# A change to a kernel

A Trainium2 kernel in Tile for eight cores. Each change is traced through the code before it is run; then its result is given, and at the end why.

## The inputs

From the reference program:

~~~python
D_MODEL = 1024
BATCH = 1
SEQ = 256
DEPTH = 2
GRID_W = 64
CTX_LEN = 256
D_FF = 2816
MIX_W = D_MODEL
A_W = MIX_W // 2
B_W = MIX_W - A_W
GMLP_GROUPS = 4
GMLP_CH = A_W // GMLP_GROUPS
GMLP_CHUNK = 128
HGRN_HEADS = 4
HGRN_K = B_W // HGRN_HEADS
HGRN_V = B_W // HGRN_HEADS
HGRN_CHUNK = 64
IN_W = 2 * A_W + 5 * B_W
N_MOD = 9
EPS = 1e-6
POS_THETA = 10000.0
kernel_name = "hybrid_gmlp_hgrn2_diffusion_trunk"
_first_inputs = setup_float32
_narrow_inputs = setup_float32
~~~

The reference program's inputs, by name, type and shape, before any split over the cores:

~~~text
x: bfloat16 [1, 256, 1024]
c: bfloat16 [1, 1024]
ctx: bfloat16 [1, 256, 1024]
c_ctx: bfloat16 [1024]
w_ada: bfloat16 [2, 1024, 9216]
b_ada: bfloat16 [2, 9216]
norm_ffn1_g: bfloat16 [2, 1024]
norm_mix_g: bfloat16 [2, 1024]
norm_ffn2_g: bfloat16 [2, 1024]
ffn1_w1: bfloat16 [2, 1024, 2816]
ffn1_w3: bfloat16 [2, 1024, 2816]
ffn1_w2: bfloat16 [2, 2816, 1024]
ffn2_w1: bfloat16 [2, 1024, 2816]
ffn2_w3: bfloat16 [2, 1024, 2816]
ffn2_w2: bfloat16 [2, 2816, 1024]
w_in: bfloat16 [2, 1024, 3584]
w_out: bfloat16 [2, 1024, 1024]
gmlp_ws: bfloat16 [2, 4, 128, 128]
gmlp_bs: bfloat16 [2, 4, 128]
gmlp_norm_g: bfloat16 [2, 512]
hgrn_lb_fwd: bfloat16 [2, 512]
hgrn_lb_bwd: bfloat16 [2, 512]
hgrn_norm_g: bfloat16 [2, 512]
norm_final_g: bfloat16 [1024]
~~~

## The kernel

This version passes the check below.

~~~python
import numpy as np
import ml_dtypes
import concourse.bass as bass
from concourse import mybir
BF = mybir.dt.bfloat16
F16 = mybir.dt.float16
F32 = mybir.dt.float32
ACT = mybir.ActivationFunctionType
ALU = mybir.AluOpType
GROUPS = [list(range(8))]
ALL = ("core_a", "core_b", "hbm")
QUAD = ("core_a", "core_b")
D = 1024
FF = 352
LEVELS = [64, 32, 16, 8, 4, 2, 1]
CLAMP = -40.0
RP = 258
MP = 130
LAT, CTX = 0, 1
ORDER = """
C.g L.g W.3 C.u0 A.late A.B0 C.u1 C.u2 C.d C.e
L.u0 L.u1 C.s L.u2 C.g C.b0 L.d L.e
C.zt C.zf L.s C.st C.hg L.g C.su L.b0 W.2 C.sc0 L.zt C.sc1 L.zf C.po C.sp L.st A.C0 L.hg L.su C.si W.3 L.sc0 L.sc1 C.wo L.po C.g L.sp W.3 L.si
C.u0 C.u1 L.wo L.g C.u2 A.A1 C.d C.e
L.u0 L.u1 C.s L.u2 A.B1 C.g L.d L.e
C.u0 C.u1 L.s C.u2 L.g C.b1 C.d C.e
L.u0 L.u1 C.s L.u2 C.g L.b1 L.d L.e
C.zt W.3 L.s C.st C.su L.g A.C1 W.6 L.zt L.zf W.6 L.st L.hg L.su W.6 L.sc0 W.3 L.sc1 W.3 L.po L.sp W.2 L.si W.12 L.wo W.4
L.g W.8 L.u0 L.u1 L.u2 L.d L.e W.8 L.s
"""
def input_shard_spec():
    s3 = (None, None, ALL)
    return {
        "x": s3,
        "ctx": s3,
        "norm_ffn1_g": (None, ALL),
        "norm_mix_g": (None, ALL),
        "norm_ffn2_g": (None, ALL),
        "ffn1_w1": s3,
        "ffn1_w3": s3,
        "ffn1_w2": (None, ALL, None),
        "ffn2_w1": s3,
        "ffn2_w3": s3,
        "ffn2_w2": (None, ALL, None),
        "w_out": s3,
        "gmlp_ws": (None, QUAD, None, None),
        "gmlp_bs": (None, QUAD, None),
        "gmlp_norm_g": (None, QUAD),
        "hgrn_lb_fwd": (None, QUAD),
        "hgrn_lb_bwd": (None, QUAD),
        "hgrn_norm_g": (None, QUAD),
        "norm_final_g": (ALL,),
    }
def _tables():
    n = 128
    idx = np.arange(n)
    cf = np.zeros((n, 8, n), np.float16)
    cb = np.zeros((n, 8, n), np.float16)
    mask = np.zeros((n, 2, 512), np.float32)
    for l, m in enumerate(LEVELS):
        for t in range(n):
            a = t // (2 * m) * 2 * m
            mid = a + m
            if t < mid:
                cf[t + 1:mid, l, t] = 1
                cb[t:mid, l, t] = 1
            else:
                cf[mid:t + 1, l, t] = 1
                cb[mid:t, l, t] = 1
        jf = jb = 0
        for b in range(n // (2 * m)):
            a = b * 2 * m
            for o in range(m):
                mask[a:a + m, 0, l * 64 + b * m + o] = 1
                mask[a + m:a + 2 * m, 1, l * 64 + b * m + o] = 1
    for t in range(n):
        cf[:t + 1, 7, t] = 1
        cb[t:, 7, t] = 1
    for j in range(64):
        mask[j, 0, 448 + j] = 1
        mask[64 + j, 1, 448 + j] = 1
    cef = (idx[:, None] > idx[None, :]).astype(np.float16)
    ceb = (idx[:, None] < idx[None, :]).astype(np.float16)
    t16 = np.concatenate([cf.reshape(n, -1), cb.reshape(n, -1), cef, ceb], axis=1)
    tbf = mask.reshape(n, -1).astype(ml_dtypes.bfloat16)
    ident = np.eye(n, dtype=ml_dtypes.bfloat16)
    rows = np.repeat(np.arange(4), 64).astype(np.float32)
    cols = np.tile(np.arange(64), 4).astype(np.float32)
    q = D // 4
    freq = (10000.0 ** (-np.arange(q, dtype=np.float32) / q)).astype(np.float32)
    ar = rows[:, None] * freq[None]
    ac = cols[:, None] * freq[None]
    pos = np.concatenate([np.sin(ar), np.cos(ar), np.sin(ac), np.cos(ac)], axis=-1)
    pos = np.ascontiguousarray(pos.T.astype(np.float32))
    flags = np.zeros((8, 128, 2), np.float32)
    for r in range(8):
        flags[r, :, 0] = r % 2
        flags[r, :, 1] = 1 - r % 2
    return t16, tbf, ident, pos, flags
ISSUE = {}
class K:
    def __init__(self, tc, ins, out):
        self.tc, self.nc, self.ins, self.out = tc, tc.nc, ins, out
        self.last_pe = None
    def t(self, shape, dt, name, bufs=None, tag=None):
        kw = {} if bufs is None else {"bufs": bufs}
        return self.sb.tile(shape, dt, name=name, tag=tag or name, **kw)
    def ps(self, tag, shape=(128, 512), dt=F32):
        return self.pp[tag].tile(list(shape), dt, name=tag, tag=tag)
    def pe(self, inst):
        if self.last_pe is not None:
            self.tc.add_manual_dep(
                inst.ins, self.last_pe,
                mybir.DependencyInfo(mybir.DependencyClass.NoSync, mybir.DependencyReason.DATA),
                reason="PE order")
        self.last_pe = inst.ins.name
        return inst
    def mm(self, *a, **kw):
        return self.pe(self.nc.tensor.matmul(*a, **kw))
    def tr(self, *a, **kw):
        return self.pe(self.nc.tensor.transpose(*a, **kw))
    def sigma(self, out, z, tmp, np_=128, ln_out=None):
        a = self.nc.scalar.activation
        a(tmp, z, ACT.Exp, scale=-1.0)
        ln_out = tmp if ln_out is None else ln_out
        a(ln_out, tmp, ACT.Ln, bias=self.one[:np_])
        a(out, ln_out, ACT.Exp, scale=-1.0)
    def rsqrt(self, out, in_, n, np_=128):
        a = self.nc.scalar.activation
        a(out, in_, ACT.Ln, scale=1.0 / n, bias=self.eps[:np_])
        a(out, out, ACT.Exp, scale=-0.5)
    def exchange(self, name, parts):
        with self.tc.collective(replica_groups=GROUPS, shared_outs=[p[0] for p in parts],
                                sems=len(parts), stream=name) as cc:
            incs = []
            for sem, (dst, src, kind, pat) in zip(cc.sems, parts):
                incs.append(cc.remote_dma_broadcast_einops(dst, src, remote_sem=sem, **{kind: pat}))
            for sem, inc, p in zip(cc.sems, incs, parts):
                cc.wait_inc(sem, inc, acquire=[p[0]])
    def setup(self):
        nc, ins = self.nc, self.ins
        t16, tbf, ident, pos, flags = _tables()
        d_t16 = nc.inline_tensor(t16, name="tab16")
        d_tbf = nc.inline_tensor(tbf, name="tabbf")
        d_id = nc.inline_tensor(ident, name="tabid")
        d_pos = nc.inline_tensor(pos, name="tabpos")
        d_fl = nc.inline_tensor(flags, name="tabflags")
        self.wq = []
        self.wA, self.wB, self.wC, self.w13, self.w2, self.win, self.wo = {}, {}, {}, {}, {}, {}, {}
        rowsA = self.t([32, 128], BF, "rowsA")
        nc.sync.dma_start(rowsA[0:8, :], ins["c"].rearrange("o (k p) -> (o k) p", p=128))
        nc.sync.dma_start(rowsA[8:16, :], ins["c_ctx"].rearrange("(k p) -> k p", p=128))
        xrow = {}
        for s, nm in ((CTX, "ctx"), (LAT, "x")):
            xr = self.t([128, 2, 128], BF, f"xrow{s}")
            nc.sync.dma_start(xr[:], ins[nm].rearrange("o (a p) f -> p (o a) f", p=128))
            xrow[s] = xr
        self.load_w13(0, 1, (0,), nc.scalar)
        self.ident = self.t([128, 128], BF, "ident")
        nc.scalar.dma_start(self.ident[:], d_id[:, :])
        nc.scalar.dma_start(rowsA[16:18, :], ins["norm_ffn1_g"][:, :])
        nc.scalar.preload_act_table_set("natural_log_exp_and_others")
        pid = nc.partition_id()
        self.pid = pid
        self.head = nc.s_assert_within(pid >> 1, 0, 3)
        self.partner = nc.s_assert_within(pid + 1 - (pid & 1) * 2, 0, 7)
        self.one = self.t([128, 1], F32, "one")
        nc.vector.memset(self.one[:], 1.0)
        self.eps = self.t([128, 1], F32, "eps")
        nc.vector.memset(self.eps[:], 1e-6)
        self.ones_bf = self.t([128, 128], BF, "ones_bf")
        nc.vector.memset(self.ones_bf[:], 1.0)
        self.ones_f16 = self.t([128, 1], F16, "ones_f16")
        nc.vector.memset(self.ones_f16[:], 1.0)
        self.load_ada(0, "A")
        nc.scalar.dma_start(rowsA[18:20, :], self.bias_rows(0, "A"))
        post = self.t([128, 256], F32, "post", None, "a")
        nc.sync.dma_start(post[:], d_pos[bass.ds(pid * 128, 128), :])
        self.load_w13(0, 1, (4,))
        rowsB = self.t([32, 128], BF, "rowsB")
        self.bcol = {(0, "A"): (0, 18)}
        r = 0
        for l, part, n in ((0, "B", 3), (0, "C", 4), (1, "A", 2), (1, "B", 3), (1, "C", 4)):
            nc.sync.dma_start(rowsB[r:r + n, :], self.bias_rows(l, part))
            self.bcol[l, part] = (1, r)
            r += n
        self.gpos = {}
        for nm in ("mix", "ffn2", "gmlp", "hgrn"):
            src = ins[f"norm_{nm}_g" if nm in ("mix", "ffn2") else f"{nm}_norm_g"]
            nc.sync.dma_start(rowsB[r:r + 2, :], src[:, :])
            self.gpos[nm] = r
            r += 2
        nc.sync.dma_start(rowsB[r:r + 1, :], ins["norm_final_g"].rearrange("(o f) -> o f", o=1))
        self.gfcol = r
        nb = r + 1
        self.load_ada(0, "B")
        self.load_w2(0, 1)
        fl = self.t([128, 2], F32, "flags")
        nc.sync.dma_start(fl[:], d_fl[bass.ds(pid, 1), :, :].rearrange("o p f -> p (o f)"))
        self.phi, self.nphi = fl[:, 0:1], fl[:, 1:2]
        lbraw = self.t([128, 2, 2, 128], BF, "lbraw")
        for d, nm in enumerate(("hgrn_lb_fwd", "hgrn_lb_bwd")):
            nc.gpsimd.dma_start(lbraw[:, d], ins[nm][:, :].partition_broadcast(128))
        self.bs = self.t([128, 2, 128], BF, "bs")
        nc.gpsimd.dma_start(self.bs[:], ins["gmlp_bs"].rearrange("l o t -> (l o) t").partition_broadcast(128))
        self.load_win(0)
        self.tab16 = self.t([128, 2304], F16, "tab16")
        self.wdma(self.tab16[:], d_t16[:, :])
        self.tabbf = self.t([128, 1024], BF, "tabbf")
        self.wdma(self.tabbf[:], d_tbf[:, :])
        wsr = self.t([128, 2, 128], BF, "wsr")
        nc.sync.dma_start(wsr[:], ins["gmlp_ws"].rearrange("l o t s -> t (l o) s"))
        self.load_ada(0, "C")
        self.load_wo(0)
        self.load_w13(0, 2)
        self.load_w2(0, 2)
        self.load_ada(1, "A")
        self.load_w13(1, 1)
        self.load_ada(1, "B")
        self.load_w2(1, 1)
        self.load_win(1)
        self.load_ada(1, "C")
        self.load_wo(1)
        self.load_w13(1, 2)
        self.load_w2(1, 2)
        self.x = {}
        for s in (LAT, CTX):
            px = self.ps("sm", (128, 1024), BF)
            for a in range(2):
                self.tr(px[:, a * 128:(a + 1) * 128], xrow[s][:, a, :], self.ident[:])
            xt = self.t([128, 256], F32, f"x{s}", 2)
            if s == LAT:
                nc.vector.tensor_tensor(xt[:], px[:, :256], post[:], op=ALU.add)
            else:
                nc.vector.tensor_copy(xt[:], px[:, :256])
            self.x[s] = xt
        self.junk = self.t([128, 512], BF, "junk")
        nc.vector.memset(self.junk[:], 1.0)
        zc = self.t([16, 128], F32, "c_z")
        nc.vector.tensor_scalar(zc[:], rowsA[0:16, :], CLAMP, None, op0=ALU.max)
        tm = self.t([16, 128], F32, "c_t")
        sg = self.t([16, 128], F32, "c_s")
        self.sigma(sg[:], zc[:], tm[:], 16)
        scr = self.t([16, 128], BF, "c_o")
        nc.vector.tensor_tensor(scr[:], rowsA[0:16, :], sg[:], op=ALU.mult)
        pt = self.ps("sm", (128, 512), BF)
        self.tr(pt[:, :16], scr[:], self.ident[0:16, 0:16])
        self.sc = self.t([128, 8, 2], BF, "sc")
        nc.vector.tensor_copy(self.sc[:], pt[:, 0:16].rearrange("p (s k) -> p k s", s=2))
        pt = self.ps("sm", (128, 512), BF)
        self.tr(pt[:, :20], rowsA[0:20, :], self.ident[0:20, 0:20])
        colsA = self.t([128, 20], F32, "colsA")
        nc.vector.tensor_copy(colsA[:], pt[:, :20])
        self.mods = {}
        self.bcols = {0: colsA}
        self.do_ada(0, "A")
        self.mb = {}
        self.lateargs = (rowsB, nb, lbraw, wsr)
    def late_setup(self):
        nc = self.nc
        rowsB, nb, lbraw, wsr = self.lateargs
        pt = self.ps("sm", (128, 512), BF)
        self.tr(pt[:, :nb], rowsB[0:nb, :], self.ident[0:nb, 0:nb])
        colsB = self.t([128, 32], F32, "colsB")
        nc.vector.tensor_copy(colsB[:, :nb], pt[:, :nb])
        self.bcols[1] = colsB
        self.half8 = self.t([8, 2, 128], BF, "half8")
        for h, f in enumerate((self.nphi, self.phi)):
            nc.vector.tensor_scalar(self.half8[:, h], self.ones_bf[0:8, :], f[0:8], None, op0=ALU.mult)
        z = self.t([128, 2, 128], F32, "lb_z", None, "zf")
        nc.vector.tensor_tensor(z[:], lbraw[:, :, 1, :], lbraw[:, :, 0, :], op=ALU.subtract)
        nc.vector.tensor_scalar(z[:], z[:], CLAMP, None, op0=ALU.max)
        tm2 = self.t([128, 2, 128], F32, "lb_t", None, "lt")
        self.lb = self.t([128, 2, 128], F32, "lb")
        self.sigma(self.lb[:], z[:], tm2[:])
        self.omlb = self.t([128, 2, 128], F32, "omlb")
        nc.vector.tensor_scalar(self.omlb[:], self.lb[:], -1.0, 1.0, op0=ALU.mult, op1=ALU.add)
        self.wsT = self.t([128, 2, 128], BF, "wsT")
        for l in range(2):
            p = self.ps("sm", (128, 1024), BF)
            self.tr(p[:, :128], wsr[:, l, :], self.ident[:])
            nc.vector.tensor_copy(self.wsT[:, l, :], p[:, :128])
    def wdma(self, out, in_):
        ins = self.nc.sync.dma_start(out, in_).ins
        if len(self.wq) >= 3:
            self.tc.add_manual_dep(
                ins, self.wq[-3].name,
                mybir.DependencyInfo(mybir.DependencyClass.Sync, mybir.DependencyReason.DATA),
                reason="weight loads in turn")
        self.wq.append(ins)
    def bias_rows(self, l, part):
        b, pid = self.ins["b_ada"], self.pid
        if part == "A":
            return b[l].rearrange("(j f) -> j f", f=1024)[0:2, bass.ds(pid * 128, 128)]
        n, base = {"B": (384, 2048), "C": (512, 5120)}[part]
        return b[l, bass.ds(pid * n + base, n)].rearrange("(j p) -> j p", p=128)
    def gcol(self, which, l):
        if which == "ffn1":
            return self.bcols[0][:, 16 + l:17 + l]
        c = self.gpos[which] + l
        return self.bcols[1][:, c:c + 1]
    def load_ada(self, l, part):
        src, pid = self.ins["w_ada"][l], self.pid
        if part == "A":
            w = self.t([128, 8, 256], BF, "wA")
            for j in (1, 0):
                self.wdma(w[:, :, j * 128:(j + 1) * 128],
                          src[:, bass.ds(pid * 128 + j * 1024, 128)].rearrange("(k p) c -> p k c", p=128))
            self.wA[l] = w
            return
        n, base = {"B": (384, 2048), "C": (512, 5120)}[part]
        w = self.t([128, 8, n], BF, f"w{part}")
        for k in range(0, 8, 4):
            self.wdma(w[:, k:k + 4],
                      src[k * 128:(k + 4) * 128, bass.ds(pid * n + base, n)].rearrange("(k p) c -> p k c", p=128))
        (self.wB if part == "B" else self.wC)[l] = w
    def load_w13(self, l, f, ks=(0, 4), eng=None):
        if 0 in ks:
            self.w13[l, f] = self.t([128, 8, 2 * FF], BF, f"w13_{f}")
        w = self.w13[l, f]
        for k in ks:
            for h, nm in enumerate((f"ffn{f}_w1", f"ffn{f}_w3")):
                dst = w[:, k:k + 4, h * FF:(h + 1) * FF]
                src = self.ins[nm][l, k * 128:(k + 4) * 128, :].rearrange("(k p) c -> p k c", p=128)
                if eng is None:
                    self.wdma(dst, src)
                else:
                    eng.dma_start(dst, src)
    def load_w2(self, l, f):
        w2 = self.t([128, 3, 1024], BF, f"w2_{f}")
        src = self.ins[f"ffn{f}_w2"]
        self.wdma(w2[:, 0:2, :], src[l, 0:256, :].rearrange("(k p) c -> p k c", p=128))
        self.wdma(w2[:96, 2, :], src[l, 256:352, :])
        self.w2[l, f] = w2
    def load_win(self, l):
        w = self.t([128, 8, 896], BF, "win")
        for j, blk in enumerate((3, 4, 5, 1, 0, 2, 6)):
            self.wdma(
                w[:, :, j * 128:(j + 1) * 128],
                self.ins["w_in"][l, :, bass.ds(self.head * 128 + blk * 512, 128)].rearrange(
                    "(k p) c -> p k c", p=128))
        self.win[l] = w
    def load_wo(self, l):
        w = self.t([128, 8, 128], BF, "wo")
        self.wdma(w[:], self.ins["w_out"][l].rearrange("(k p) c -> p k c", p=128))
        self.wo[l] = w
    def do_ada(self, l, part):
        nc = self.nc
        w, n = {"A": (self.wA, 2), "B": (self.wB, 3), "C": (self.wC, 4)}[part]
        w = w[l]
        bi, off = self.bcol[l, part]
        p = self.ps("sm")
        for j in range(n):
            for k in range(8):
                self.mm(p[:, 2 * j:2 * j + 2], w[:, k, j * 128:(j + 1) * 128], self.sc[:, k, :],
                                 start=(k == 0), stop=(k == 7))
        m = self.t([128, n, 2], F32, f"msend{part}{l}")
        nc.vector.tensor_tensor(m[:], p[:, :2 * n].rearrange("p (j s) -> p j s", s=2),
                                self.bcols[bi][:, off:off + n].unsqueeze(2).broadcast_to([128, n, 2]), op=ALU.add)
        if part == "A":
            self.mods[l, part] = (None, m)
            return
        g = self.t([128, 8 * n, 2], F32, f"mods{part}{l}")
        self.exchange("mods", [(g[:].rearrange("p (r j) s -> p r (j s)", r=8), m[:].rearrange("p j s -> p (j s)"),
                                "repeat", "R p f -> S p R f")])
        own = self.t([128, n, 2], F32, f"own{part}{l}")
        nc.vector.tensor_copy(
            own[:], g[:].rearrange("p (m k) s -> p m k s", k=8)[:, :, bass.ds(self.pid, 1), :].rearrange(
                "p m o s -> p (m o) s"))
        self.mods[l, part] = (g, own)
    def mod_part(self, l, j):
        part, base = ("A", 0) if j < 2 else (("B", 2) if j < 5 else ("C", 5))
        return self.mods[l, part], j - base
    def mod_own(self, l, j, s):
        (g, own), jj = self.mod_part(l, j)
        return own[:, jj, s:s + 1]
    def mod_all(self, l, j, s):
        (g, own), jj = self.mod_part(l, j)
        return g[:, jj * 8:(jj + 1) * 8, s:s + 1]
    def sq_row(self, s):
        nc = self.nc
        sq = self.t([128, 256], BF, "sq")
        nc.scalar.activation(sq[:], self.x[s][:], ACT.Square)
        p = self.ps("sm")
        self.mm(p[0:1, :256], self.ones_bf[:, 0:1], sq[:], start=True, stop=True)
        row = self.t([1, 2, 256], BF, f"row{s}")
        nc.vector.tensor_copy(row[:, 0], p[0:1, :256])
        nc.vector.tensor_tensor(row[:, 1], p[0:1, :256], row[:, 0], op=ALU.subtract)
        return row
    def gscale(self, l, site, s):
        nc = self.nc
        gs = self.t([128, 1], F32, f"gs{s}", 2)
        j = {"ffn1": 1, "mix": 4, "ffn2": 7}[site]
        nc.vector.scalar_tensor_tensor(gs[:], self.mod_own(l, j, s), 1.0, self.gcol(site, l), op0=ALU.add, op1=ALU.mult)
        return gs
    def gather_ffn(self, l, site, s):
        nc = self.nc
        shift = {"ffn1": 0, "ffn2": 6}[site]
        xs = self.t([128, 257], BF, f"xs{s}")
        with self.tc.high_priority():
            gs = self.gscale(l, site, s)
            nc.vector.tensor_copy(xs[:, 256:257], self.mod_own(l, shift, s))
            nc.vector.tensor_scalar(xs[:, 0:256], self.x[s][:], gs[:], None, op0=ALU.mult)
            row = self.sq_row(s)
            rv = self.t([128, 8, RP], BF, f"xg{s}")
            rows = self.t([8, 2, 256], BF, f"rows{s}")
            self.exchange(f"s{s}", [
                (rv[:, :, 0:257], xs[:], "repeat", "R p f -> S p R f"),
                (rows[:].rearrange("p a f -> p (a f)"), row[:].rearrange("p a f -> p (a f)"), "repeat", "R p f -> S (R p) f"),
            ])
        return rv, rows
    def ffn(self, l, f, s):
        nc = self.nc
        site = f"ffn{f}"
        rv, rows = self.gather_ffn(l, site, s)
        yield "g"
        w, w2 = self.w13[l, f], self.w2[l, f]
        hid = self.t([128, 3, 256], BF, f"hid{s}")
        for j in range(3):
            m = 128 if j < 2 else 96
            pa = []
            for h in range(2):
                p = self.ps("mm")
                for k in range(8):
                    c0 = h * FF + j * 128
                    self.mm(p[:m, :257], w[:, k, c0:c0 + m], rv[:, k, 0:257], start=(k == 0), stop=(k == 7))
                pa.append(p)
            p1, p3 = pa
            if j == 0:
                with self.tc.high_priority():
                    pr = self.ps("sm")
                    for a in range(2):
                        self.mm(pr[:, :256], self.ones_bf[0:8, :], rows[:, a], start=(a == 0), stop=(a == 1))
                    r = self.t([128, 256], F32, f"rbc{s}")
                    self.rsqrt(r[:], pr[:, :256], D)
            y1 = self.t([128, 256], BF, "y1_", 3)
            nc.vector.tensor_tensor(y1[:m], p1[:m, :256], r[:m], op=ALU.mult)
            zc = self.t([128, 256], BF, "zc_", 3)
            nc.vector.tensor_scalar(zc[:m], y1[:m], p1[:m, 256:257], CLAMP, op0=ALU.add, op1=ALU.max)
            tm = self.t([128, 256], F32, "tm_", 3)
            sg = self.t([128, 256], BF, "sg_", 3)
            self.sigma(sg[:m], zc[:m], tm[:m], m)
            y3 = self.t([128, 256], BF, "y3_", 3)
            nc.vector.tensor_tensor(y3[:m], p3[:m, :256], r[:m], op=ALU.mult)
            w3 = self.t([128, 256], BF, "w3_", 3)
            nc.vector.scalar_tensor_tensor(w3[:m], y3[:m], p3[:m, 256:257], zc[:m], op0=ALU.add, op1=ALU.mult)
            nc.vector.tensor_tensor(hid[:m, j, :], w3[:m], sg[:m], op=ALU.mult)
            yield f"u{j}"
        snd = self.t([128, 8, 256], BF, f"asend{s}")
        pd = [self.ps("mm") for o in range(4)]
        def down(o, i, js):
            c0 = (2 * o + i) * 128
            for j in js:
                m = 128 if j < 2 else 96
                self.mm(pd[o][:, i * 256:(i + 1) * 256], w2[:m, j, c0:c0 + 128], hid[:m, j, :],
                        start=(j == 0), stop=(j == 2))
        for o in range(4):
            down(o, 0, (0, 1))
        for o in range(4):
            down(o, 0, (2,))
            down(o, 1, (0, 1, 2))
            dst = snd[:, 2 * o:2 * o + 2, :].rearrange("p a b -> p (a b)")
            if o % 2 == 0:
                nc.scalar.copy(dst, pd[o][:])
            else:
                nc.vector.tensor_copy(dst, pd[o][:])
            if o == 1:
                yield "d"
        rcv = self.t([128, 8, 256], BF, f"arecv{s}", 2, f"rcv{s}")
        self.exchange(f"s{s}", [(rcv[:], snd[:], "rearrange", "R p S f -> S p R f")])
        yield "e"
        gate = {1: 2, 2: 8}[f]
        with self.tc.high_priority():
            gh = self.t([128, 1], F32, f"gh{s}", 2)
            nc.vector.tensor_scalar(gh[:], self.mod_own(l, gate, s), 0.5, None, op0=ALU.mult)
            p = self.ps("mm")
            for k in range(8):
                self.mm(p[:, :256], self.ident[:], rcv[:, k, :], start=(k == 0), stop=(k == 7))
            self.update(s, p[:, :256], gh[:])
        yield "s"
    def update(self, s, psum, col):
        xn = self.t([128, 256], F32, f"x{s}", 2)
        self.nc.vector.scalar_tensor_tensor(xn[:], psum, col, self.x[s][:], op0=ALU.mult, op1=ALU.add)
        self.x[s] = xn
    def mixer_bias(self, l, s):
        nc = self.nc
        sh = self.t([128, 8, 1], BF, f"shb{s}")
        nc.vector.tensor_copy(sh[:], self.mod_all(l, 3, s))
        p = self.ps("mm")
        for k in range(8):
            self.mm(p[:], sh[:, k, :].broadcast_to([128, 128]), self.win[l][:, k, 0:512], start=(k == 0), stop=(k == 7))
        b = self.t([128, 512], F32, f"mbias{s}")
        nc.scalar.copy(b[:], p[:])
        self.mb[l, s] = b
    def mixer(self, l, s, full):
        nc = self.nc
        xs = self.t([128, 4, 256], BF, "xsm", 2)
        rv = self.t([128, 8, MP], BF, f"xm{s}")
        rows = self.t([8, 2, 256], BF, f"rows{s}")
        with self.tc.high_priority():
            gs = self.gscale(l, "mix", s)
            nc.vector.tensor_scalar(xs[:], self.x[s][:].unsqueeze(1).broadcast_to([128, 4, 256]), gs[:], None,
                                    op0=ALU.mult)
            row = self.sq_row(s)
            nc.vector.tensor_copy(rv[:, :, 128:129], self.mod_all(l, 3, s))
            self.exchange(f"s{s}", [
                (rv[:, :, 0:128], xs[:].rearrange("p d (h t) -> p (d h) t", h=2), "rearrange", "R p S f -> S p R f"),
                (rows[:].rearrange("p a f -> p (a f)"), row[:].rearrange("p a f -> p (a f)"), "repeat", "R p f -> S (R p) f"),
            ])
        yield "g"
        mb = self.mb[l, s]
        with self.tc.high_priority():
            p = self.ps("sm")
            ha = [(h, a) for h in range(2) for a in range(2)]
            for n_, (h, a) in enumerate(ha):
                self.mm(p[:, 0:128], self.half8[:, h], rows[:, a, h * 128:(h + 1) * 128], start=(n_ == 0), stop=(n_ == 3))
            for n_, (h, a) in enumerate(ha):
                self.mm(p[:, 128:129], rows[:, a, h * 128:(h + 1) * 128], self.half8[:, h, 0:1], start=(n_ == 0),
                        stop=(n_ == 3))
            rr = self.t([128, 129], F32, f"rm{s}")
            self.rsqrt(rr[:], p[:, 0:129], D)
            rbc, rcol = rr[:, 0:128], rr[:, 128:129]
            w = self.win[l]
            n = 512 if full else 384
            pt = self.ps("mm")
            for k in range(8):
                self.mm(pt[:, :n], rv[:, k, 0:128], w[:, k, 0:n], start=(k == 0), stop=(k == 7))
            zf = self.t([128, 256], F32, "zf")
            nc.vector.scalar_tensor_tensor(zf[:], pt[:, 0:256], rcol, mb[:, 0:256], op0=ALU.mult, op1=ALU.add)
            nc.vector.tensor_scalar(zf[:], zf[:], CLAMP, None, op0=ALU.max)
            v = self.t([128, 128], BF, f"v{s}")
            nc.vector.scalar_tensor_tensor(v[:], pt[:, 256:384], rcol, mb[:, 256:384], op0=ALU.mult, op1=ALU.add)
            if full:
                y = self.t([128, 4, 128], BF, f"y{s}")
                nc.vector.scalar_tensor_tensor(y[:, 0], pt[:, 384:512], rcol, mb[:, 384:512], op0=ALU.mult, op1=ALU.add)
            lt = self.t([128, 256], F32, "lt")
            gate = self.t([128, 256], F32, "gate")
            gl = self.t([128, 256], F16, f"gl{s}")
            if l == 0:
                self.sigma(gate[:], zf[:], lt[:], ln_out=gl[:])
                gsign = -1.0
            else:
                self.sigma(gate[:], zf[:], lt[:])
                nc.vector.tensor_tensor(gate[:], gate[:], self.omlb[:].rearrange("p d k -> p (d k)"), op=ALU.mult)
                nc.vector.tensor_tensor(gate[:], gate[:], self.lb[:].rearrange("p d k -> p (d k)"), op=ALU.add)
                nc.scalar.activation(gl[:], gate[:], ACT.Ln)
                gsign = 1.0
            kt = self.t([128, 256], BF, f"kt{s}")
            nc.vector.tensor_scalar(kt[:], gate[:], -1.0, 1.0, op0=ALU.mult, op1=ALU.add)
        yield "zt"
        if full:
            pz = self.ps("mm")
            for j in range(3):
                for k in range(8):
                    self.mm(pz[:, j * 129:(j + 1) * 129], w[:, k, 512 + j * 128:640 + j * 128], rv[:, k, 0:129],
                                     start=(k == 0), stop=(k == 7))
            pzv = pz[:, :387].rearrange("p (j t) -> p j t", t=129)
            nc.vector.tensor_tensor(y[:, 1:4], pzv[:, :, 0:128], rbc.unsqueeze(1).broadcast_to([128, 3, 128]), op=ALU.mult)
            for j in (1, 2, 0):
                nc.vector.tensor_scalar(y[:, j + 1], y[:, j + 1], pzv[:, j, 128:129], None, op0=ALU.add)
            a = self.t([128, 4, 128], F32, "a")
            c0 = 1.5957691216057308
            c1 = 0.044715 * c0
            tm = self.t([128, 4, 128], F32, "atm")
            sg = self.t([128, 4, 128], BF, "asg")
            nc.vector.tensor_scalar(a[:, 2:4], y[:, 2:4], CLAMP, None, op0=ALU.max)
            nc.scalar.activation(tm[:, 2:4], a[:, 2:4], ACT.Exp, scale=-1.0)
            nc.vector.tensor_tensor(a[:, 0:2], y[:, 0:2], y[:, 0:2], op=ALU.mult)
            nc.vector.scalar_tensor_tensor(a[:, 0:2], a[:, 0:2], c0 / c1, y[:, 0:2], op0=ALU.add, op1=ALU.mult)
            nc.vector.tensor_scalar(a[:, 0:2], a[:, 0:2], CLAMP / c1, None, op0=ALU.max)
            nc.scalar.activation(tm[:, 0:2], a[:, 0:2], ACT.Exp, scale=-c1)
            nc.scalar.activation(tm[:], tm[:], ACT.Ln, bias=self.one[:])
            nc.scalar.activation(sg[:], tm[:], ACT.Exp, scale=-1.0)
            g = self.t([128, 4, 128], BF, f"g{s}")
            nc.vector.tensor_tensor(g[:], y[:], sg[:], op=ALU.mult)
            yield "zf"
        with self.tc.high_priority():
            pe = self.ps("sm")
            tail = self.tab16[:, 2048:2304]
            for d in range(2):
                self.mm(pe[:, d * 128:(d + 1) * 128], tail[:, d * 128:(d + 1) * 128], gl[:, d * 128:(d + 1) * 128],
                                 start=True, stop=True)
                self.mm(pe[:, 256 + d:257 + d], gl[:, d * 128:(d + 1) * 128], self.ones_f16[:], start=True, stop=True)
            usnd = self.t([128, 258], BF, f"usnd{s}")
            ee = self.t([128, 256], BF, "ee")
            nc.scalar.activation(ee[:], pe[:, 0:256], ACT.Exp, scale=gsign)
            dd = self.t([128, 2], F32, f"dd{s}")
            nc.scalar.activation(dd[:], pe[:, 256:258], ACT.Exp, scale=gsign)
            nc.vector.tensor_copy(usnd[:, 256:258], dd[:])
            nc.vector.tensor_tensor(ee[:], ee[:], kt[:], op=ALU.mult)
        yield "st"
        if full:
            kT, Es = self.decays(s, gl, kt, gsign)
            yield "hg"
        with self.tc.high_priority():
            pu = self.ps("sm")
            for d in range(2):
                self.mm(pu[:, d * 128:(d + 1) * 128], ee[:, d * 128:(d + 1) * 128], v[:], start=True, stop=True)
            uown = self.t([128, 256], F32, f"uown{s}")
            nc.vector.tensor_copy(usnd[:, 0:256], pu[:, 0:256])
            nc.scalar.copy(uown[:], pu[:, 0:256])
            ug = self.t([128, 8, 258], BF, f"ug{s}", 2, f"rcv{s}")
            self.exchange(f"s{s}", [(ug[:], usnd[:], "repeat", "R p f -> S p R f")])
            par = self.t([128, 258], F32, f"par{s}")
            nc.vector.tensor_copy(par[:], ug[:, bass.ds(self.partner, 1), :].rearrange("p o f -> p (o f)"))
        z = dict(rv=rv, rbc=rbc, rcol=rcol, pt=pt, mb=mb, v=v, gl=gl, kt=kt, gsign=gsign, uown=uown, par=par, dd=dd)
        if full:
            z.update(g=g, kT=kT, Es=Es)
        if s == CTX:
            self.s0 = self.ctx_state(z)
        yield "su"
        if full:
            yield from self.mixer_rest(l, s, z)
    def decays(self, s, gl, kt, gsign):
        nc = self.nc
        pk = self.ps("sm", (128, 1024), BF)
        for d in range(2):
            self.tr(pk[:, d * 128:(d + 1) * 128], kt[:, d * 128:(d + 1) * 128], self.ident[:])
        kT = self.t([128, 3, 128], BF, f"kT{s}")
        nc.vector.tensor_copy(kT[:, 0:2].rearrange("p a b -> p (a b)"), pk[:, 0:256])
        nc.vector.tensor_tensor(kT[:, 2], kT[:, 0], kT[:, 1], op=ALU.add)
        Es = []
        for d in range(2):
            E = self.t([128, 8, 128], BF, "E", 2)
            for h in range(2):
                pd = self.ps("mm")
                self.mm(pd[:], gl[:, d * 128:(d + 1) * 128],
                        self.tab16[:, d * 1024 + h * 512:d * 1024 + (h + 1) * 512], start=True, stop=True)
                nc.scalar.activation(E[:, 4 * h:4 * h + 4].rearrange("p a b -> p (a b)"), pd[:], ACT.Exp,
                                     scale=gsign)
            Es.append(E)
        return kT, Es
    def ctx_state(self, z):
        nc = self.nc
        par, uown, dd = z["par"], z["uown"], z["dd"]
        co = self.t([128, 4], F32, "ctxco")
        out = []
        for d in range(2):
            first = (self.nphi, self.phi)[d]
            other = (self.phi, self.nphi)[d]
            nc.vector.scalar_tensor_tensor(co[:, 2 * d:2 * d + 1], par[:, 256 + d:257 + d], first, other,
                                           op0=ALU.mult, op1=ALU.add)
            nc.vector.scalar_tensor_tensor(co[:, 2 * d + 1:2 * d + 2], dd[:, d:d + 1], other, first,
                                           op0=ALU.mult, op1=ALU.add)
            st = self.t([128, 128], F32, f"sctx{d}")
            nc.vector.tensor_scalar(st[:], uown[:, d * 128:(d + 1) * 128], co[:, 2 * d:2 * d + 1], None, op0=ALU.mult)
            nc.vector.scalar_tensor_tensor(st[:], par[:, d * 128:(d + 1) * 128], co[:, 2 * d + 1:2 * d + 2], st[:],
                                           op0=ALU.mult, op1=ALU.add)
            out.append(st)
        return out
    def state_in(self, s, z, s0):
        nc = self.nc
        par = z["par"]
        res = []
        for d in range(2):
            first = (self.nphi, self.phi)[d]
            other = (self.phi, self.nphi)[d]
            si = self.t([128, 128], BF, f"sin{s}{d}")
            if s0 is None:
                nc.vector.tensor_scalar(si[:], par[:, d * 128:(d + 1) * 128], other, None, op0=ALU.mult)
            else:
                c = self.t([128, 1], F32, f"sinc{d}")
                nc.vector.scalar_tensor_tensor(c[:], par[:, 256 + d:257 + d], other, first, op0=ALU.mult, op1=ALU.add)
                tmp = self.t([128, 128], F32, f"sint{d}")
                nc.vector.tensor_scalar(tmp[:], par[:, d * 128:(d + 1) * 128], other, None, op0=ALU.mult)
                nc.vector.scalar_tensor_tensor(si[:], s0[d][:], c[:], tmp[:], op0=ALU.mult, op1=ALU.add)
            res.append(si)
        return res
    def mixer_rest(self, l, s, z):
        nc = self.nc
        g = z["g"]
        vg, uT, qT, ogT = g[:, 0], g[:, 1], g[:, 2], g[:, 3]
        kT, Es = z["kT"], z["Es"]
        Q = []
        AA = self.t([128, 2, 512], BF, "AA", 2)
        for d in range(2):
            E = Es[d]
            kk = self.t([128, 7, 128], BF, "KK", 2)
            nc.vector.tensor_tensor(kk[:], E[:, 0:7], kT[:, d:d + 1].broadcast_to([128, 7, 128]), op=ALU.mult)
            qq = self.t([128, 8, 128], BF, "QQ", 4)
            nc.vector.tensor_tensor(qq[:], E[:], qT.unsqueeze(1).broadcast_to([128, 8, 128]), op=ALU.mult)
            psc = self.ps("mm")
            for i, m in enumerate(LEVELS):
                rhs = qq[:, i].rearrange("p (b h m) -> p b h m", h=2, m=m)[:, :, 1 - d, :]
                self.mm(psc[:, i * 64:(i + 1) * 64].rearrange("p (b m) -> p b m", m=m), kk[:, i], rhs,
                        start=True, stop=True)
            self.mm(psc[:, 448:512], kT[:, 2], qT[:, d * 64:(d + 1) * 64], start=True, stop=True)
            nc.vector.tensor_tensor(AA[:, d], psc[:], self.tabbf[:, d * 512:(d + 1) * 512], op=ALU.mult)
            Q.append(qq)
            yield f"sc{d}"
        po = self.ps("mm")
        v = z["v"]
        self.mm(po[:, 0:128].rearrange("p (d t) -> p d t", d=2), v[:], AA[:, :, 448:512], start=True, stop=False,
                         skip_group_check=True)
        for d in range(2):
            for i, m in enumerate(LEVELS):
                o = po[:, 0:128].rearrange("p (b h m) -> p b h m", h=2, m=m)[:, :, 1 - d, :]
                self.mm(o, v[:], AA[:, d, i * 64:(i + 1) * 64].rearrange("p (b m) -> p b m", m=m),
                                 start=False, stop=False, skip_group_check=True)
        yield "po"
        ms = self.t([128, 2, 128], BF, f"ms{s}")
        vsq = self.t([128, 128], F32, "vsq")
        vss = self.t([128, 1], F32, "vss")
        nc.scalar.activation(vsq[:], vg, ACT.Square, accum_out=vss[:])
        vrs = self.t([128, 1], F32, "vrs")
        self.rsqrt(vrs[:], vss[:], 128)
        vn = self.t([128, 128], BF, "vn")
        nc.vector.tensor_scalar(vn[:], vg, vrs[:], None, op0=ALU.mult)
        pg = self.ps("sm")
        self.mm(pg[:, 0:128], vn[:], self.wsT[:, l, :], start=True, stop=True)
        sv = self.t([128, 128], BF, "sv")
        nc.vector.scalar_tensor_tensor(sv[:], pg[:, 0:128], self.gcol("gmlp", l), self.bs[:, l, :], op0=ALU.mult, op1=ALU.add)
        nc.vector.tensor_tensor(ms[:, 0], sv[:], uT, op=ALU.mult)
        yield "sp"
        sin = self.state_in(s, z, None if s == CTX else self.s0)
        for d in range(2):
            self.mm(po[:, 0:128], sin[d][:], Q[d][:, 7, :], start=False, stop=(d == 1), skip_group_check=True)
        osq = self.t([128, 128], BF, "osq")
        nc.scalar.activation(osq[:], po[:, 0:128], ACT.Square)
        pn = self.ps("sm")
        self.mm(pn[:, 0:128], self.ones_bf[:], osq[:], start=True, stop=True)
        ors = self.t([128, 128], F32, "ors")
        self.rsqrt(ors[:], pn[:, 0:128], 128)
        ob = self.t([128, 128], F32, "ob")
        nc.vector.scalar_tensor_tensor(ob[:], po[:, 0:128], self.gcol("hgrn", l), ogT, op0=ALU.mult, op1=ALU.mult)
        nc.vector.tensor_tensor(ms[:, 1], ob[:], ors[:], op=ALU.mult)
        mr = self.t([128, 8, 2, 128], BF, f"mr{s}", 2, f"rcv{s}")
        self.exchange(f"s{s}", [(mr[:].rearrange("p r a t -> p r (a t)"), ms[:].rearrange("p a t -> p (a t)"), "repeat",
                                 "R p f -> S p R f")])
        yield "si"
        wo = self.wo[l]
        p = self.ps("mm")
        for i in range(8):
            a, h = i // 4, i % 4
            self.mm(p[:, :256].rearrange("p (r t) -> p r t", r=2), wo[:, i, :], mr[:, 2 * h:2 * h + 2, a, :],
                             start=(i == 0), stop=(i == 7))
        with self.tc.high_priority():
            self.update(s, p[:, :256], self.mod_own(l, 5, s))
        yield "wo"
    def warm(self, n):
        for _ in range(n):
            self.mm(self.wbank[:], self.ones_bf[:], self.junk[:], start=True, stop=True)
    def final(self):
        nc = self.nc
        x = self.x[LAT]
        xb = self.t([128, 256], BF, "xfin")
        nc.vector.tensor_scalar(xb[:], x[:], self.bcols[1][:, self.gfcol:self.gfcol + 1], None, op0=ALU.mult)
        sq = self.t([128, 256], BF, "sq")
        nc.scalar.activation(sq[:], x[:], ACT.Square)
        p = self.ps("sm", (128, 1024), BF)
        for a in range(2):
            self.tr(p[:, a * 128:(a + 1) * 128], xb[:, a * 128:(a + 1) * 128], self.ident[:])
        pq = self.ps("sm")
        for a in range(2):
            self.mm(pq[:, a:a + 1], sq[:, a * 128:(a + 1) * 128], self.ones_bf[:, 0:1], start=True, stop=True)
        xt = self.t([128, 130], F32, "xfinT")
        nc.vector.tensor_copy(xt[:, 0:128].bitcast(BF), p[:, :256])
        nc.scalar.copy(xt[:, 128:130], pq[:, 0:2])
        fr = self.t([128, 8, 130], F32, "fr", 2, "rcv0")
        self.exchange("s0", [(fr[:], xt[:], "repeat", "R p f -> S p R f")])
        ss = self.t([128, 2], F32, "fss")
        nc.vector.tensor_reduce(ss[:], fr[:, :, 128:130].rearrange("p r a -> p a r"),
                                axis=mybir.AxisListType.X, op=ALU.add)
        rs = self.t([128, 2], F32, "frs")
        self.rsqrt(rs[:], ss[:], D)
        for a in range(2):
            o = self.t([128, 8, 128], BF, "fo", 2, "E")
            nc.vector.tensor_scalar(o[:], fr[:, :, a * 64:(a + 1) * 64].bitcast(BF), rs[:, a:a + 1], None, op0=ALU.mult)
            (nc.sync if a == 0 else nc.scalar).dma_start(self.out[0, a * 128:(a + 1) * 128, :],
                                                         o[:].rearrange("p r f -> p (r f)"))
    def stream(self, s):
        for l in range(2):
            yield from self.ffn(l, 1, s)
            yield from self.mixer(l, s, s == LAT or l == 0)
            if s == LAT or l == 0:
                yield from self.ffn(l, 2, s)
    def run(self):
        tc = self.tc
        with tc.sbuf_pool(name="sb", bufs=1) as sb, tc.psum_pool(name="pmm", bufs=5) as pmm, \
                tc.psum_pool(name="psm", bufs=2) as psm, tc.psum_pool(name="pwm", bufs=1) as pwm:
            self.sb = sb
            self.pp = {"mm": pmm, "sm": psm}
            self.wbank = pwm.tile([128, 512], F32, name="wbank", tag="wbank")
            self.setup()
            gen = {"C": self.stream(CTX), "L": self.stream(LAT)}
            for word in ORDER.split():
                who, step = word.split(".")
                if who == "W":
                    self.warm(int(step))
                elif word == "A.late":
                    self.late_setup()
                elif step[0] == "b":
                    self.mixer_bias(int(step[1]), {"C": CTX, "L": LAT}[who])
                elif who == "A":
                    self.do_ada(int(step[1]), step[0])
                else:
                    got = next(gen[who])
                    assert got == step, (word, got)
            for g in gen.values():
                assert next(g, None) is None
            self.final()
            self.issue_order()
    def issue_order(self):
        block = self.nc.cur_bb.bb.instructions
        for engine, order in ISSUE.items():
            ours = [i for i in block if str(i.engine).split(".")[-1] == engine and movable(i)]
            if len(order) != len(ours):
                continue
            for a, b in zip(order, order[1:]):
                self.tc.add_manual_dep(
                    ours[b], ours[a].name,
                    mybir.DependencyInfo(mybir.DependencyClass.NoSync, mybir.DependencyReason.DATA),
                    reason="issue order")
def movable(inst):
    return type(inst).__name__ in ("InstActivation", "InstTensorScalarPtr", "InstTensorTensor", "InstTensorCopy",
                                   "InstTensorReduce", "InstRemoteDMABroadcastHostgenTriggerAnt")
def kernel(tc, ins, outs):
    K(tc, ins, outs[0]).run()
~~~

## The check

Each version is built for the chip and then run in the instruction-level simulator with its race detector on. The run must end, and the outputs must be finite and agree with the reference within bounds. A version can fail by a data race, a semaphore race, a deadlock, NaN or inf, wrong values, a read of memory that it has not written, or a refusal by the build. The simulator fills memory that was never written with NaN and refuses most reads of bytes that still belong to an earlier tile. Tile gives a tile its slot at its first write; tiles of one tag take their slots in the order in which the code first writes them, while other ready work may be reordered; a deadlock over slots is found when the kernel is built.

## Change 1, to the kernel above

~~~diff
--- before.py
+++ after.py
@@ -18,8 +18,8 @@
 MP = 130
 LAT, CTX = 0, 1
 ORDER = """
-C.g L.g W.3 C.u0 A.late A.B0 C.u1 C.u2 C.d C.e
-L.u0 L.u1 C.s L.u2 C.g C.b0 L.d L.e
+C.g L.g W.3 C.u0 A.late C.u1 A.B0 C.u2 C.d C.e
+L.u0 L.u1 C.s L.u2 C.g C.b0 L.d L.e A.late2
 C.zt C.zf L.s C.st C.hg L.g C.su L.b0 W.2 C.sc0 L.zt C.sc1 L.zf C.po C.sp L.st A.C0 L.hg L.su C.si W.3 L.sc0 L.sc1 C.wo L.po C.g L.sp W.3 L.si
 C.u0 C.u1 L.wo L.g C.u2 A.A1 C.d C.e
 L.u0 L.u1 C.s L.u2 A.B1 C.g L.d L.e
@@ -178,26 +178,29 @@
         nc.sync.dma_start(post[:], d_pos[bass.ds(pid * 128, 128), :])
         self.load_w13(0, 1, (4,))
         rowsB = self.t([32, 128], BF, "rowsB")
-        self.bcol = {(0, "A"): (0, 18)}
-        r = 0
-        for l, part, n in ((0, "B", 3), (0, "C", 4), (1, "A", 2), (1, "B", 3), (1, "C", 4)):
-            nc.sync.dma_start(rowsB[r:r + n, :], self.bias_rows(l, part))
-            self.bcol[l, part] = (1, r)
-            r += n
+        self.bcol = {(0, "A"): (0, 18), (1, "A"): (1, 14)}
+        for part, n, r in (("B", 3, 0), ("C", 4, 6)):
+            base = {"B": 2048, "C": 5120}[part]
+            nc.scalar.dma_start(rowsB[r:r + 2 * n, :].rearrange("(l j) p -> l j p", l=2),
+                                ins["b_ada"][:, bass.ds(pid * n * 128 + base, n * 128)].rearrange("l (j p) -> l j p", p=128))
+            self.bcol[0, part] = (1, r)
+            self.bcol[1, part] = (1, r + n)
+        nc.scalar.dma_start(rowsB[14:16, :], self.bias_rows(1, "A"))
         self.gpos = {}
+        r = 16
         for nm in ("mix", "ffn2", "gmlp", "hgrn"):
             src = ins[f"norm_{nm}_g" if nm in ("mix", "ffn2") else f"{nm}_norm_g"]
-            nc.sync.dma_start(rowsB[r:r + 2, :], src[:, :])
+            nc.gpsimd.dma_start(rowsB[r:r + 2, :], src[:, :])
             self.gpos[nm] = r
             r += 2
-        nc.sync.dma_start(rowsB[r:r + 1, :], ins["norm_final_g"].rearrange("(o f) -> o f", o=1))
+        nc.gpsimd.dma_start(rowsB[r:r + 1, :], ins["norm_final_g"].rearrange("(o f) -> o f", o=1))
         self.gfcol = r
         nb = r + 1
+        fl = self.t([128, 2], F32, "flags")
+        nc.scalar.dma_start(fl[:], d_fl[bass.ds(pid, 1), :, :].rearrange("o p f -> p (o f)"))
+        self.phi, self.nphi = fl[:, 0:1], fl[:, 1:2]
         self.load_ada(0, "B")
         self.load_w2(0, 1)
-        fl = self.t([128, 2], F32, "flags")
-        nc.sync.dma_start(fl[:], d_fl[bass.ds(pid, 1), :, :].rearrange("o p f -> p (o f)"))
-        self.phi, self.nphi = fl[:, 0:1], fl[:, 1:2]
         lbraw = self.t([128, 2, 2, 128], BF, "lbraw")
         for d, nm in enumerate(("hgrn_lb_fwd", "hgrn_lb_bwd")):
             nc.gpsimd.dma_start(lbraw[:, d], ins[nm][:, :].partition_broadcast(128))
@@ -267,6 +270,9 @@
         self.half8 = self.t([8, 2, 128], BF, "half8")
         for h, f in enumerate((self.nphi, self.phi)):
             nc.vector.tensor_scalar(self.half8[:, h], self.ones_bf[0:8, :], f[0:8], None, op0=ALU.mult)
+    def late_setup2(self):
+        nc = self.nc
+        rowsB, nb, lbraw, wsr = self.lateargs
         z = self.t([128, 2, 128], F32, "lb_z", None, "zf")
         nc.vector.tensor_tensor(z[:], lbraw[:, :, 1, :], lbraw[:, :, 0, :], op=ALU.subtract)
         nc.vector.tensor_scalar(z[:], z[:], CLAMP, None, op0=ALU.max)
@@ -789,6 +795,8 @@
                     self.warm(int(step))
                 elif word == "A.late":
                     self.late_setup()
+                elif word == "A.late2":
+                    self.late_setup2()
                 elif step[0] == "b":
                     self.mixer_bias(int(step[1]), {"C": CTX, "L": LAT}[who])
                 elif who == "A":
~~~

### Trace

1. The diff, hunk by hunk.
 - `ORDER`: `A.B0` moves from before `C.u1` to after it, and `A.late2` is added at the end of the second line, before `C.zt`.
 - `setup`, `rowsB` (32 x 128 bf16): five bias loads on sync become two two-layer loads and one (1, "A") load, all on scalar. `self.bcol` is renumbered. The norm rows move from sync to gpsimd.
 - `flags`: its load moves from sync to scalar and stands before `load_ada(0, "B")`.
 - `late_setup` is cut after `half8`. The `lb`, `omlb` and `wsT` part becomes `late_setup2` (tags `zf`, `lt`, `lb`, `omlb`, `wsT`, PSUM `sm`).
 - `run`: a branch for `A.late2`.

2. Row numbers. The loop `(("B", 3, 0), ("C", 4, 6))` runs twice. First trip: n=3, r=0, rows 0 to 5, `bcol[0,"B"]=(1,0)`, `bcol[1,"B"]=(1,3)`. Last trip: n=4, r=6, rows 6 to 13, `bcol[0,"C"]=(1,6)`, `bcol[1,"C"]=(1,10)`. Then `rowsB[14:16, :]` takes (1, "A"), matching `(1, "A"): (1, 14)`. With `r = 16`, the four norms take rows 16, 18, 20 and 22, and the final norm takes row 24. So `gfcol` is 24 and `nb` is 25. The old sum 3+4+2+3+4 is also 16, so the norm rows do not move. Rows 0 to 24 are each named once, and `self.tr(pt[:, :nb], rowsB[0:nb, :], ...)` reads exactly those rows.

3. Source of the joined loads. `ins["b_ada"][:, bass.ds(pid * n * 128 + base, n * 128)]` starts at pid*384+2048 for B and pid*512+5120 for C. These are the old `pid * n + base` with n=384 and 512. At pid=7, C ends at 3584+5120+512 = 9216 = 9*1024, the row's end. Layer l and block j give `[l, j, p]`. Destination row r + l*n + j agrees with `bcol[l, part] = r + l*n`, so the values are correct if the destination addresses as written.

4. Does the destination address as written? `rowsB[r:r + 2 * n, :].rearrange("(l j) p -> l j p", l=2)` splits the partition axis. For B the pattern is l stepping 3 partitions with count 2, j stepping 1 partition with count 3, and p with count 128. The Trainium skill's DMA page warns that an SBUF-side pattern whose non-leading dim steps whole partitions builds but mis-addresses, because the partition comes from dim 0 only. If j reached the queue as a separate dim, rows 1, 2, 4 and 5 would stay unwritten, and the transpose would read NaN.

5. What tells this case from the page's example: `(k p) f -> p k f` interchanges the two axes and cannot be one step. Here the order is kept: 3 partitions is exactly count 3 times step 1, so l and j form one run of 6 consecutive partitions, and for C one run of 8. Collapsed, dim 0 has step one row and count 2n, which is the shape of the old loads. Element order is the same on both sides: 2*3*128 = 768 and 2*4*128 = 1024. The lines do not show whether the collapse is done before the instruction is made. Flat partition-times-row indexing gives the intended rows. The hazard remains open at the hardware level and is the largest doubt.

6. Are the moved queues legal? The loads are plain copies from bf16 inputs to bf16 tiles, with flags fp32 to fp32, so there is no cast or transpose. SP, ACT and gpsimd can all issue them. Loads from two engines into one tile hit disjoint rows, and the transpose's dependence on every writer of `rowsB` is generated by Tile. Different queues have no mutual order and need none here.

7. `flags` in its new place. `pid` is set above, `d_fl` is made at the top, and `self.phi, self.nphi` are assigned before `late_setup` builds `half8` and before `ctx_state`. The removed sync loads carried no `wdma` entry, so the chain `self.wq[-3]` keeps the same members in the same order.

8. Does moving `A.B0` break a reader? Part B covers j=2 to 4. The first reader is `gate = {1: 2, 2: 8}[f]` in the ffn's last step, `C.s`, in the second line. `A.B0` now runs in the first line after `C.u1`, so `mods[0, "B"]` exists by then. Its bias comes from `bcols[1]`, set in `A.late`, still earlier. `sc` and `wB` are from setup. The exchange stream `mods` keeps its order B0, C0, B1 and so on across all cores.

9. Readers of the delayed tiles. Outside `late_setup2`, `omlb` and `lb` are read only under the `else` of `if l == 0`, from the last mixer lines. `wsT` is first read in `C.sp`, in line three. Both follow `A.late2`. `half8` stays in `A.late`, before `C.zt`.

10. Could the slots deadlock? `lb_z` holds tag `zf` with one slot, and `lb_t` holds `lt`. The mixer's first writes of both are in `C.zt`, after `A.late2`; the old order had them first too. Their last uses are inside `sigma`, so they release without waiting on the mixer. The two `sm` tiles in `late_setup2` are transposed and copied at once. Earlier `sm` tiles of `sq_row`, `C.u0` and `L.u0` are drained by Vector or Scalar, whose inputs precede this point on the PE chain. `A.B0` takes one `sm` slot, and its bias add waits on its matmuls and on `colsB`, so no cycle appears.

11. Dispatch. `A.late2` is tested before `step[0] == "b"` and before `who == "A"`, so `do_ada` is not called with it. `late_setup2` defines `nc` and unpacks `lateargs`, set at the end of `setup`.

12. Weighing. Indices, sources, queues, order and slots close. The riskiest new access is the split destination of the two joined bias loads. It would show as unwritten rows of `rowsB` if j were carried as a separate dim. The line that closes it in the printed code is `"(l j) p -> l j p"`, which keeps partition order and names 2n consecutive rows. The forecast is a pass, with real doubt left on that pattern.

Verdict before the run: it passes the check (chance of passing: 62 in 100).

### Result

The version read memory that it had not written, or went out of bounds.

~~~text
concourse.bass_interp.WorkerFailure: Worker process crashed during simulation: 1 (exit code 1), 2 (exit code 1), 3 (exit code 1), 4 (exit code 1), 5 (exit code 1), 6 (exit code 1), 7 (exit code 1), 8 (exit code 1)
Worker 1 raised ValueError: rowsB_174: access pattern [[384, 2], [1, 384]] at element offset 0, with 2-byte elements, spans bytes [0, 768) of each partition, counted from the tensor's first byte there, but the tensor's bytes there are [0, 256). On trn2 a run past the end does not wrap into the next partition: it lands on whatever is allocated after the tensor in the same one. Keep the access inside the tensor, or allocate one tensor that covers the whole range
(The other workers' errors are in this exception's `raised`, and on stderr.)
~~~

## Trying a fix

Step 4 named the fault. Element step 384 with count 2 is three rows of 128, for `l`; `j` and `p` merged into `[1, 384]`, so each run spans 768 bytes against the 256 that `rowsB` has per partition. The patch gives each layer its own plain row slice as destination.

~~~diff
--- before.py
+++ after.py
@@ -181,9 +181,7 @@
         self.bcol = {(0, "A"): (0, 18), (1, "A"): (1, 14)}
         for part, n, r in (("B", 3, 0), ("C", 4, 6)):
-            base = {"B": 2048, "C": 5120}[part]
-            nc.scalar.dma_start(rowsB[r:r + 2 * n, :].rearrange("(l j) p -> l j p", l=2),
-                                ins["b_ada"][:, bass.ds(pid * n * 128 + base, n * 128)].rearrange("l (j p) -> l j p", p=128))
-            self.bcol[0, part] = (1, r)
-            self.bcol[1, part] = (1, r + n)
+            for l in range(2):
+                nc.scalar.dma_start(rowsB[r + l * n:r + (l + 1) * n, :], self.bias_rows(l, part))
+                self.bcol[l, part] = (1, r + l * n)
         nc.scalar.dma_start(rowsB[14:16, :], self.bias_rows(1, "A"))
         self.gpos = {}
~~~

Every destination is now a row slice with the partitions in dim 0, and each source is the `bias_rows` slice that the passing kernel used. Rows 0 to 13 are covered once and `bcol` keeps its numbers. The scalar queue carries two more loads. What remains is a fault that the crash hid, in the moved `A.B0` or the split setup; steps 8 to 10 find none, so a pass is likely. Chance of passing: 88 in 100.

The patched version passed the check.

The run confirms that plain row slices clear the refusal and that the moved queues, `A.B0` and the split setup pass together; no hunk was tested alone, and the patched version was not run on a chip. The patch cures the fault and adds no order. It gives up the joining of the layers: four bias loads on scalar stand where the change had two. No other printed load splits the partition axis of its tile.

## Why change 1 failed

The rule is the one that the Trainium skill's DMA page gives for SBUF-side patterns: the partition comes from dim 0 only, and later steps stay inside that partition's row. The old loads kept to it with `rowsB[r:r + n, :]`. A chip would be harmed too (not run): by that page the pattern builds, runs and writes past the tensor in the same partition; it follows that of the B load's rows 1, 2, 4 and 5 would stay unwritten.

The trace in hindsight. The forecast was wrong. Step 4 reached the place, named the page's warning and even the unwritten rows; step 5 then argued it away. It assumed that because the order is kept, l and j "form one run of 6 consecutive partitions", and leaned on the page's example being an interchange. The warning makes no exception for kept order: it concerns a non-leading dim that steps whole partitions, and the interchange is only its example. The merge that came about was of the other pair, j with p.

Writing the pattern as step and count pairs against the 256-byte row would have shown the overrun. Step 12 called the rearrange itself "the line that closes it", though that line is the fault. Steps 4 and 12 also tied the failure to j staying a separate dim and to unwritten rows read later; the load's own access was refused first. Step 5's remark that flat indexing gives the intended rows is true and beside the point, since the queues do not index that way.

The rest of the weighing held: the patched version kept the row numbers, the queues, the place of `A.B0` and the split setup, and passed.

To carry over. When a change views an SBUF tile of a DMA with its partition axis split into two dims, write the pattern as step and count pairs and check that only dim 0 moves between partitions and that the rest fits one row's bytes; keeping the row order does not make it legal.
